# A change to a kernel

A Trainium2 kernel in Tile. Each change is traced through the code before it is run; then its result is given, and at the end why.

## The inputs

From the reference program:

~~~python
D_MODEL = 1024
BATCH = 1
SEQ = 256
DEPTH = 2
CHUNK = 64
MEM_LEN = 256
Q_BLOCK = 128
N_MIXERS = 2
DA_HEADS = 6
DA_HEAD_DIM = 64
DA_WIDTH = DA_HEADS * 2 * DA_HEAD_DIM
HG_HEADS = 6
HG_KEY_DIM = 128
HG_VAL_DIM = 128
HG_KEY_WIDTH = HG_HEADS * HG_KEY_DIM
HG_VAL_WIDTH = HG_HEADS * HG_VAL_DIM
MEM_HEADS = 4
MEM_HEAD_DIM = 64
MEM_WIDTH = MEM_HEADS * MEM_HEAD_DIM
MIX_WIDTH = DA_WIDTH + MEM_WIDTH
D_FF_DENSE = 2816
N_EXPERTS = 8
TOP_K = 2
D_FF_EXPERT = 3584
EPS = 1e-6
MASK_VALUE = -1e30
N_A = (DEPTH + 1) // 2
N_B = DEPTH // 2
kernel_name = "hybrid_diffattn_hgrn2_moe_trunk"
F32 = jnp.float32
_drawn_inputs = setup_inputs
def setup_inputs(seed: int = 0) -> dict:
    key = jax.random.key(seed)
    ks = iter(jax.random.split(key, 40))
    D = D_MODEL
    res = (2.0 * DEPTH) ** -0.5
    def nrm(shape, scale):
        return jax.random.normal(next(ks), shape, F32) * scale
    def gain(shape):
        return 1.0 + 0.02 * jax.random.normal(next(ks), shape, F32)
    return {
        "x": nrm((BATCH, SEQ, D), 1.0),
        "mem": nrm((BATCH, MEM_LEN, D), 1.0),
        "a_norm_mix": gain((N_A, D)),
        "a_w_in": nrm((N_A, D, 3 * DA_WIDTH + MEM_WIDTH), D ** -0.5),
        "a_lam_q1": nrm((N_A, DA_HEAD_DIM), 0.1),
        "a_lam_k1": nrm((N_A, DA_HEAD_DIM), 0.1),
        "a_lam_q2": nrm((N_A, DA_HEAD_DIM), 0.1),
        "a_lam_k2": nrm((N_A, DA_HEAD_DIM), 0.1),
        "a_subln": gain((N_A, 2 * DA_HEAD_DIM)),
        "a_mem_norm": gain((N_A, D)),
        "a_w_mem_kv": nrm((N_A, D, 2 * MEM_WIDTH), D ** -0.5),
        "a_w_out": nrm((N_A, MIX_WIDTH, D), MIX_WIDTH ** -0.5 * res),
        "b_norm_mix": gain((N_B, D)),
        "b_w_in": nrm((N_B, D, 2 * HG_KEY_WIDTH + 2 * HG_VAL_WIDTH + MEM_WIDTH), D ** -0.5),
        "b_lb_logits": nrm((N_B, HG_KEY_WIDTH), 0.5),
        "b_out_norm": gain((N_B, HG_VAL_DIM)),
        "b_mem_norm": gain((N_B, D)),
        "b_w_mem_kv": nrm((N_B, D, 2 * MEM_WIDTH), D ** -0.5),
        "b_w_out": nrm((N_B, HG_VAL_WIDTH + MEM_WIDTH, D), (HG_VAL_WIDTH + MEM_WIDTH) ** -0.5 * res),
        "dense_norm": gain((N_A, D)),
        "dense_w_gate_up": nrm((N_A, D, 2 * D_FF_DENSE), D ** -0.5),
        "dense_w_down": nrm((N_A, D_FF_DENSE, D), D_FF_DENSE ** -0.5 * res),
        "moe_norm": gain((N_B, D)),
        "moe_router": nrm((N_B, D, N_EXPERTS), D ** -0.5),
        "moe_w_gate_up": nrm((N_B, N_EXPERTS, D, 2 * D_FF_EXPERT), D ** -0.5),
        "moe_w_down": nrm((N_B, N_EXPERTS, D_FF_EXPERT, D), D_FF_EXPERT ** -0.5 * res),
        "final_norm": gain((D,)),
    }
def setup_inputs(seed=0):
    import zlib
    import numpy as np
    out = dict(_drawn_inputs(seed))
    spreads = {}
    factors = {'a_lam_k1': 3.43,
     'a_lam_q2': 3.707,
     'a_subln': 7.065,
     'a_mem_norm': 8.0,
     'b_norm_mix': 4.832,
     'b_out_norm': 24.296,
     'b_mem_norm': 27.337,
     'dense_norm': 4.795,
     'moe_norm': 11.164,
     'final_norm': 7.884}
    for name, (base, spread) in spreads.items():
        noise = np.random.default_rng([zlib.crc32(name.encode()), seed]).standard_normal(out[name].shape)
        drawn = base * np.exp(spread * noise) if base else spread * noise
        out[name] = __import__('jax').numpy.asarray(drawn.astype(out[name].dtype))
    for name, factor in factors.items():
        out[name] = (out[name] * factor).astype(out[name].dtype)
    return out
~~~

## The kernel

This version passes the check below. Parts that the changes do not touch are left out, as marked.

~~~python
import math
from contextlib import ExitStack
import numpy as np
import concourse.bass as bass
import concourse.tile as tile
from concourse import mybir
from concourse._compat import with_exitstack
F32 = mybir.dt.float32
F32R = mybir.dt.float32r
I32 = mybir.dt.int32
AF = mybir.ActivationFunctionType
ALU = mybir.AluOpType
AX = mybir.AxisListType
P = 128
D = 1024
S = 256
M = 256
KB = D // P
NH = 6
DW = 768
MH = 4
MD = 64
FFD = 2816
NE = 8
FFE = 3584
NJ = FFE // 512
CAP = 128
EPS = 1e-6
LAM0 = 0.8 - 0.6 * float(np.exp(-0.3 * 0))
SLOPES = [float(np.float32(2.0 ** (-8.0 * (i + 1) / NH))) for i in range(NH)]
BIG = 1e32
TINY = 2.0 ** -63
TW = 2048
C_ID, C_UP, C_ONE, C_IOTA, C_END = 0, 128, 256, 384, 512
T_DIST, T_END = 0, 384
R_SUB, R_ON, R_LAM, R_END = 0, 128, 256, 512
G_A, G_AM, G_D, G_B, G_BM, G_COLS = range(6)
RAW, RAW2, HL = 3, 8, 3
SB = 4
NT = 10 + 4 + 4 + 33 + 13 + 4
def _consts():
    c = np.zeros((P, C_END), np.float32)
    i = np.arange(P)
    c[:, C_ID:C_ID + P] = np.eye(P)
    c[:, C_UP:C_UP + P] = i[:, None] < i[None, :]
    c[:, C_ONE:C_ONE + P] = 1.0
    c[:, C_IOTA:C_IOTA + P] = i[None, :]
    t = np.zeros((P, T_END), np.float32)
    k = np.arange(S)
    for off, q0, nk in ((0, 0, 128), (128, 128, 256)):
        q = q0 + i
        d = np.abs(q[:, None] - k[None, :nk]).astype(np.float32)
        t[:, off:off + nk] = np.where(k[None, :nk] // 64 <= q[:, None] // 64, d, BIG)
    u = np.zeros((P, 9, P), np.float32)
    msk = np.zeros((P, 7, 64), np.int32)
    for l in range(8):
        b = 1 << l
        for tl in range(1 + (l == 7)):
            for col in range(P):
                g = tl * P + col
                mid = g // (2 * b) * (2 * b) + b
                tau = tl * P + i
                if g >= mid:
                    u[:, l + tl, col] = (tau >= mid) & (tau <= g)
                else:
                    u[:, l + tl, col] = (tau > g) & (tau < mid)
        if l < 7:
            n = np.arange(64)
            msk[:, l] = (i[:, None] // (2 * b) == n[None, :] // b) & (i[:, None] % (2 * b) < b)
    return c, t, u.reshape(P, 9 * P), msk.reshape(P, 7 * 64)
def _kb(w, c0, n=256):
    return w[:, c0:c0 + n].reshape(KB, P, n).transpose(1, 0, 2)
def _stream(i):
    out = []
    def add(a):
        out.append(np.ascontiguousarray(a).reshape(P, TW))
    aw, bw = i["a_w_in"][0], i["b_w_in"][0]
    kv = [i["a_w_mem_kv"][0], i["b_w_mem_kv"][0]]
# ... lines 79 to 87 stand in the diff
    for t in range(4):
        add(_kb(i["a_w_out"][0], 256 * t))
    gu, dn = i["dense_w_gate_up"][0], i["dense_w_down"][0]
    for f in range(FFD // 256):
        add(_kb(gu, 256 * f))
        add(_kb(gu, FFD + 256 * f))
        if f > 0:
            add(dn[256 * (f - 1):256 * f].reshape(2, P, D).transpose(1, 0, 2))
    add(dn[FFD - 256:].reshape(2, P, D).transpose(1, 0, 2))
    for c0 in (768, 1024, 1280, 2304, 2560, 2816, 3072, 0, 256, 512, 1536, 1792, 2048):
        add(_kb(bw, c0))
    for t in range(4):
        add(_kb(i["b_w_out"][0], 256 * t))
    gu, dn = i["moe_w_gate_up"][0], i["moe_w_down"][0]
    units = [(e, j) for e in range(NE) for j in range(NJ)]
    def down(e, j):
        for h in range(2):
            add(dn[e, 512 * j:512 * j + 512, 512 * h:512 * h + 512].reshape(4, P, 512).transpose(1, 0, 2))
    for e, j in units:
        for base in (0, FFE):
            for h in range(2):
                add(gu[e, 512 * h:512 * h + 512, base + 512 * j:base + 512 * j + 512].reshape(4, P, 512).transpose(1, 0, 2))
        down(e, j)
    return np.stack(out)
class Weights:
    def __init__(self, nc, wts, pool, order, side=None):
        self.nc, self.wts, self.order, self.side = nc, wts, order, side
        self.pool, self.more = pool, None
        self.loads = self.splits = self.used = self.turn = 0
        self.raw, self.ready, self.late = [], [], []
        self.limit = self.fine = len(order)
    def load(self, parts=1):
        if self.loads >= len(self.order):
            return
        if self.more is None or self.turn % (RAW + RAW2) < RAW:
            raw = self.pool.tile([P, TW], F32, tag="raw", bufs=RAW, name="raw")
        else:
            raw = self.more.tile([P, TW], F32, tag="raw2", bufs=RAW2, name="raw2")
        self.turn += 1
        w = TW // parts
        self.raw.append(raw)
        src = self.wts[self.order[self.loads]]
        self.loads += 1
        return [lambda c=c: self.nc.sync.dma_start(raw[:, c:c + w], src[:, c:c + w]) for c in range(0, TW, w)]
    def cut(self, n):
        return 1 if n < self.fine else 2 if n < len(self.order) - 1 else 4
    def issue(self):
        for dma in self.load(self.cut(self.loads)) or ():
            dma()
    def pieces(self, parts):
        while self.loads <= self.splits:
            self.issue()
        raw = self.raw.pop(0)
        hi = self.pool.tile([P, TW], F32R, tag="hi", bufs=HL, name="hi")
        lo = self.pool.tile([P, TW], F32R, tag="lo", bufs=HL, name="lo")
        self.splits += 1
        self.ready.append((hi, lo))
        w = TW // parts
        def first(c):
            self.nc.scalar.activation(hi[:, c:c + w], raw[:, c:c + w], AF.Copy)
        def rest(c):
            self.nc.vector.tensor_tensor(out=lo[:, c:c + w], in0=raw[:, c:c + w], in1=hi[:, c:c + w].bitcast(F32), op=ALU.subtract)
# ... lines 150 to 152 left out
    def split(self, parts=1):
        if self.splits >= len(self.order):
            return
        for first, rest in self.pieces(parts):
            first()
            if self.side is not None and parts == 1:
                self.late.append(rest)
                self.side.after(3, self.catch_up)
            else:
                rest()
# ... lines 163 to 165 left out
    def next(self, held=0):
        while self.splits < min(self.used - held + HL, self.limit):
            self.split(self.cut(self.splits))
# ... lines 169 to 174 left out
        self.todo, self.n, self.at, self.base = [], 0, 0, 0
    def phase(self):
        self.base = self.at
    def add(self, pos, fn, *args):
        self.after(self.base + pos - self.at, fn, *args)
# ... lines 180 to 193 left out
def trunk(ctx, tc, xT_in, memT_in, wts, gcols, grows, rows, lbl, router, cst_in, tab_in, u_in, msk_in, out):
    nc = tc.nc
    V, A, T, G = nc.vector, nc.scalar, nc.tensor, nc.gpsimd
# ... lines 197 to 199 left out
    wp = ctx.enter_context(pool("wp", "left"))
    main = ctx.enter_context(pool("main", "left"))
    ps = ctx.enter_context(tc.tile_pool(name="ps", bufs=1, space=bass.MemoryType.PSUM))
    ctx.enter_context(tc.manual_schedule())
    def pa():
        return ps.tile([P, 512], F32, tag="a", bufs=3, name="pa")
    def pb():
        return ps.tile([P, 512], F32, tag="b", bufs=2, name="pb")
    def pc():
        return ps.tile([P, 512], F32, tag="c", bufs=3, name="pc")
    side = Side()
    W = Weights(nc, wts, wp, list(range(NT + NE * NJ * 6)), side)
# ... lines 212 to 218 left out
    W.order[NT:] = moe_order
    def mm3(o, sh, sl, mh, ml, first, last):
        T.matmul(o, lhsT=sh, rhs=mh, start=first, stop=False)
        T.matmul(o, lhsT=sh, rhs=ml, start=False, stop=False)
        T.matmul(o, lhsT=sl, rhs=mh, start=False, stop=last)
    def split(hi, lo, src):
        A.activation(hi, src, AF.Copy)
        V.tensor_tensor(out=lo, in0=src, in1=hi.bitcast(F32), op=ALU.subtract)
    def v2(o):
        return o.rearrange("p (a b) -> p a b", a=2)
    def rstd_of(ss, n, width):
        m = main.tile([P, 4], F32, name="meansq", bufs=4)
        r = main.tile([P, 4], F32, name="rstd", bufs=8)
        V.tensor_scalar(m[:, :width], ss, 1.0 / n, EPS, op0=ALU.mult, op1=ALU.add)
        G.tensor_tensor(out=r[:, :width], in0=m[:, :width], in1=nhalf[:, :width], op=ALU.pow)
        return r
    def scaled_blocks(hi, lo, xT, gi, ks):
        for k in ks:
            gk = gc[:, gi * KB + k:gi * KB + k + 1]
            A.activation(hi[:, k], xT[:, k], AF.Copy, scale=gk)
            V.scalar_tensor_tensor(lo[:, k], xT[:, k], gk, hi[:, k].bitcast(F32), op0=ALU.mult, op1=ALU.subtract)
    class Norm:
        def __init__(self):
            self.sq = {}
        def square(self, xT, ks):
            n = ks[0] // 2
            self.sq[n] = t1.tile([P, 2, S], F32, name="sq", bufs=3)
            A.activation(self.sq[n], xT[:, ks[0]:ks[0] + 2], AF.Square)
        def sum(self, ks):
            n = ks[0] // 2
            if n:
                V.tensor_tensor(out=self.sq[n], in0=self.sq[n], in1=self.sq[n - 1], op=ALU.add)
        def reduce(self):
            self.o = pc()
            for h in range(2):
                for i in range(2):
                    T.matmul(self.o[:, i:i + 1], lhsT=self.sq[KB // 2 - 1][:, h, i * P:(i + 1) * P], rhs=one,
                             start=h == 0 and i == 0, stop=h == 1 and i == 1)
        def rsqrt(self):
            self.r = rstd_of(self.o[:, 0:2], D, 2)
        def diag(self):
            self.dg = t1.tile([P, 2, P], F32, name="dg")
            for i in range(2):
                V.tensor_scalar(self.dg[:, i], ident, self.r[:, i:i + 1], None, op0=ALU.mult)
        def spread(self):
            o = pc()
            T.matmul(o[:, :S], lhsT=cst[:, C_ONE:C_ONE + P], rhs=self.dg.rearrange("p a b -> p (a b)"), start=True, stop=True)
            self.row = t1.tile([P, S], F32, name="row", bufs=2)
            A.activation(self.row, o[:, :S], AF.Copy)
        def blocks(self, at, xT, ks):
            side.after(at, self.square, xT, ks)
            side.after(at + 2, self.sum, ks)
        def plan(self, at, diag=5, spread=7):
            for d, fn in ((0, self.reduce), (2, self.rsqrt), (diag, self.diag), (spread, self.spread)):
                side.after(at + d, fn)
    def hilo():
        return (main.tile([P, KB, S], F32R, tag="hh", name="hh"), main.tile([P, KB, S], F32R, tag="hl", name="hl"))
    ALLK = tuple(range(KB))
    def group(o, act, w, tok, b, ks, first, last):
        hh, hl = act
        wh, wl = w
        for n, k in enumerate(ks):
# ... lines 281 to 288 left out
    def taken(held=0):
        return tuple(t.rearrange("p (k n) -> p k n", k=KB) for t in W.next(held))
    def product(act, tok):
        w = taken()
        o = v2(pa())
        for b in range(2):
            group(o, act, w, tok, b, ALLK, True, True)
        return o
    def products_staged(act, tok, stages, n):
        ws = [taken(m) for m in range(n)]
        os = [v2(pa()) for _ in range(n)]
        for m, ks in enumerate(stages):
# ... lines 301 to 304 left out
    def times_row(dst, o, row):
        V.tensor_tensor(out=dst, in0=o, in1=row.unsqueeze(1).to_broadcast([P, 2, S]), op=ALU.mult)
    def times_col(dst, o, r):
        for i in range(2):
            A.activation(dst[:, i], o[:, i], AF.Copy, scale=r[:, i:i + 1])
    def transposed(hi, lo, m, k2):
        o = pc()
        for k in range(2):
            for i in range(2):
                c = (2 * k2 + k) * P
                T.transpose(out=o[:, k * S + i * P:k * S + i * P + P], in_=m[:, i, c:c + P], identity=ident)
        split(hi[:, 2 * k2:2 * k2 + 2].rearrange("p a b -> p (a b)"),
              lo[:, 2 * k2:2 * k2 + 2].rearrange("p a b -> p (a b)"), o)
    class Softmax:
# ... lines 319 to 326 left out
        def exps(self):
            self.r = self.pl.tile([P, 4], F32, name="sm", bufs=4)
            n = 0
            for src in self.srcs:
                for m in range(src.shape[1]):
                    A.activation(self.s[:, n], src[:, m], AF.Exp, bias=self.mx[:, n:n + 1], scale=self.scale,
                                 accum_out=self.r[:, n:n + 1])
# ... lines 334 to 336 left out
    class MemAttention(Softmax):
        def __init__(self, pl, nb, banks, i, mixed):
            self.pl, self.nb, self.banks, self.i, self.mixed, self.pT, self.om = pl, nb, banks, i, mixed, {}, {}
        def scores(self, qm, km):
            i = self.i
            self.o = [self.banks(), self.banks()]
            for h2 in range(2):
                for hh in range(2):
                    rs = slice(hh * MD, hh * MD + MD)
                    T.matmul(self.o[hh][:, h2 * M:(h2 + 1) * M], lhsT=qm[rs, h2, i * P:(i + 1) * P], rhs=km[rs, h2],
                             start=True, stop=True)
        def maximum(self):
            s = self.pl.tile([P, MH, M], F32, tag="s", bufs=self.nb, name="sm_s")
            self.maxima(self.pl, s, [v2(self.o[0]), v2(self.o[1])], MD ** -0.5)
        def turn(self, hh):
            pt = pc()
            for h2 in range(2):
                for m in range(2):
                    n = h2 * 2 + m
                    T.transpose(out=pt[:, n * P:(n + 1) * P], in_=self.s[:, hh * 2 + h2, m * P:(m + 1) * P], identity=ident)
            self.pT[hh] = self.pl.tile([P, 4, P], F32, name="pT", bufs=2)
            A.activation(self.pT[hh].rearrange("p a b -> p (a b)"), pt, AF.Copy)
        def values(self, hh, vm):
            om = pc()
            for h2 in range(2):
                h = h2 * 2 + hh
                for m in range(2):
                    T.matmul(om[:, h2 * MD:(h2 + 1) * MD], lhsT=self.pT[hh][:, h2 * 2 + m], rhs=vm[:, m, h * MD:(h + 1) * MD],
                             start=m == 0, stop=m == 1)
            self.om[hh] = om
        def scaled(self, hh):
            V.tensor_tensor(out=self.mixed[:, self.i, DW:].rearrange("p (h2 hh d) -> p h2 hh d", h2=2, hh=2)[:, :, hh],
                            in0=self.om[hh][:, :P].rearrange("p (h d) -> p h d", h=2),
                            in1=self.r[:, 2 * hh:2 * hh + 2].unsqueeze(2).to_broadcast([P, 2, MD]), op=ALU.mult)
        def plan(self, at, qm, km, vm):
            side.add(at, self.scores, qm, km)
            side.add(at + 2, self.maximum)
            side.add(at + 5, self.exps)
            side.add(at + 9, self.invert)
            for hh in range(2):
                side.add(at + 9 + 2 * hh, self.turn, hh)
                side.add(at + 12 + 2 * hh, self.values, hh, vm)
                side.add(at + 13 + 2 * hh, self.scaled, hh)
    t1s = ExitStack()
    t1 = t1s.enter_context(pool("t1", "right"))
    gc = keep.tile([P, G_COLS * KB], F32, name="gc")
    xT = main.tile([P, KB, S], F32, tag="xT", name="xT")
    cst = keep.tile([P, C_END], F32, name="cst")
    rw = t1.tile([P, R_END], F32, name="rw")
    ident = cst[:, C_ID:C_ID + P]
    nhalf = keep.tile([P, 4], F32, name="nhalf")
    V.memset(nhalf, -0.5)
    ready = keep.tile([P, 1], F32, name="ready")
    A.activation(ready, nhalf[:, 0:1], AF.Exp)
    one = keep.tile([P, 1], F32, name="one")
    V.memset(one, 1.0)
    memT = keep.tile([P, KB, S], F32, tag="x", name="memT")
    nc.sync.dma_start(gc, gcols)
    with pool("ta", "right") as ta:
        tab = ta.tile([P, T_END], F32, name="tab")
        for h, dma in enumerate(W.load(4)):
            nc.sync.dma_start(xT[:, 2 * h:2 * h + 2], xT_in[:, 2 * h:2 * h + 2])
            dma()
        for n in range(2):
            for dma in W.load(4):
                dma()
        nc.sync.dma_start(cst, cst_in)
        act = hilo()
        for q, (first, rest) in enumerate(W.pieces(4)):
# ... lines 406 to 424 stand in the diff
        qT = ta.tile([P, 6, S], F32, name="qT")
        kT = ta.tile([P, 6, S], F32, name="kT")
        vt = ta.tile([P, 2, DW], F32, name="vt")
        qm = ta.tile([P, 2, S], F32, name="qm")
        mixed = t1.tile([P, 2, D], F32, tag="mixed", name="mixed")
        def scalars():
            ljunk = ta.tile([P, 64], F32, name="ljunk")
            for n in range(2):
                a = rw[:, R_LAM + n * 128:R_LAM + n * 128 + 64]
                b = rw[:, R_LAM + n * 128 + 64:R_LAM + n * 128 + 128]
                V.scalar_tensor_tensor(ljunk, a, 1.0, b, op0=ALU.mult, op1=ALU.mult, accum_out=lam[:, n:n + 1])
            A.activation(lam[:, 0:2], lam[:, 0:2], AF.Exp)
            V.scalar_tensor_tensor(lam[:, 2:3], lam[:, 1:2], -LAM0, lam[:, 0:1], op0=ALU.add, op1=ALU.subtract)
            V.tensor_scalar(sub, rw[:, R_SUB:R_SUB + P], 1.0 - LAM0, None, op0=ALU.mult)
        def lower():
            V.tensor_tensor(out=lb[:, 0], in0=lg, in1=lg, op=ALU.subtract)
            A.activation(lb[:, 0], lb[:, 0], AF.Exp)
            V.reciprocal(out=lb[:, 1], in_=lb[:, 0])
            V.tensor_tensor(out=lb[:, 0], in0=lb[:, 0], in1=lb[:, 1], op=ALU.mult)
            V.tensor_tensor(out=lb[:, 1], in0=lb[:, 0], in1=lb[:, 0], op=ALU.subtract)
            V.tensor_scalar(lb[:, 2], lb[:, 1], -1.0, 1.0, op0=ALU.mult, op1=ALU.add)
        class DiffAttention(Softmax):
            def __init__(self, t, i):
                self.t, self.i, self.nk = t, i, P * (i + 1)
            def scores(self):
                t, i, nk = self.t, self.i, self.nk
                self.o = [pb(), pb()]
                for h in range(2):
                    c = slice(h * nk, h * nk + nk)
                    for m in range(2):
                        rs = slice(m * 64, m * 64 + 64)
                        T.matmul(self.o[m][:, c], lhsT=qT[rs, 2 * t + h, i * P:(i + 1) * P], rhs=kT[rs, 2 * t + h, :nk],
                                 start=True, stop=True)
            def biased(self):
                t, i, nk = self.t, self.i, self.nk
                tb = tab[:, 0:128] if i == 0 else tab[:, 128:384]
                s = ta.tile([P, 4, S], F32, tag="s", bufs=SB, name="s")[:, :, :nk]
                for h in range(2):
                    for m in range(2):
                        V.scalar_tensor_tensor(s[:, 2 * h + m], tb, -8.0 * SLOPES[2 * t + h],
                                               self.o[m][:, h * nk:h * nk + nk], op0=ALU.mult, op1=ALU.add)
                self.maxima(ta, s, [s], 0.125)
            def combine(self):
                s, r = self.s, self.r
                self.invert()
                rl = ta.tile([P, 4], F32, name="rl", bufs=2)
                V.tensor_scalar(rl, r, lam[:, 2:3], None, op0=ALU.mult)
                for h in range(2):
                    V.tensor_scalar(s[:, 2 * h + 1], s[:, 2 * h + 1], rl[:, 2 * h + 1:2 * h + 2], None, op0=ALU.mult)
                    V.scalar_tensor_tensor(s[:, 2 * h], s[:, 2 * h], r[:, 2 * h:2 * h + 1], s[:, 2 * h + 1],
                                           op0=ALU.mult, op1=ALU.add)
            def turn(self):
                i, nk = self.i, self.nk
                pt = pc()
                for h in range(2):
                    for k in range(i + 1):
                        n = h * (i + 1) + k
                        T.transpose(out=pt[:, n * P:(n + 1) * P], in_=self.s[:, 2 * h, k * P:(k + 1) * P], identity=ident)
                self.aT = ta.tile([P, 2 * i + 2, P], F32, name=f"aT{i}", bufs=3)
                A.activation(self.aT, pt[:, :2 * nk].rearrange("p (a b) -> p a b", a=2 * i + 2), AF.Copy)
            def values(self):
                t, i = self.t, self.i
                self.o = pc()
                for h in range(2):
                    c = (2 * t + h) * P
                    for k in range(i + 1):
                        T.matmul(self.o[:, h * P:(h + 1) * P], lhsT=self.aT[:, h * (i + 1) + k], rhs=vt[:, k, c:c + P],
                                 start=k == 0, stop=k == i)
                self.ss = ta.tile([P, 2], F32, name="ss2", bufs=3)
                junk = ta.tile([P, P], F32, name="junk")
                for h in range(2):
                    A.activation(junk, self.o[:, h * P:(h + 1) * P], AF.Square, accum_out=self.ss[:, h:h + 1])
            def rms(self):
                self.r2 = rstd_of(self.ss, P, 2)
            def norm(self):
                t, i = self.t, self.i
                for h in range(2):
                    V.scalar_tensor_tensor(mixed[:, i, (2 * t + h) * P:(2 * t + h + 1) * P], self.o[:, h * P:(h + 1) * P],
                                           self.r2[:, h:h + 1], sub, op0=ALU.mult, op1=ALU.mult)
            def plan(self, p, v):
                i = self.i
                for pos, fn in ((p, self.scores), (p + 2, self.biased), (p + 5 + 2 * i, self.exps),
                                (p + 9 + 3 * i, self.combine), (p + 12 + 4 * i, self.turn), (v, self.values),
                                (v + 3, self.rms), (v + 6, self.norm)):
                    side.add(pos, fn)
        ma = [None, None]
        kmv = [[kp.tile([P, 2, M], F32, name=f"{c}{n}") for c in ("km", "vm")] for n, kp in ((0, ta), (1, t1))]
        def mem_scaled(n, ks):
            if ma[n] is None:
# ... lines 514 to 531 stand in the diff
            times_row((qT, kT)[n % 2][:, n // 2 * 2:n // 2 * 2 + 2], os[n] if n < 3 else product(act, False), nx.row)
# ... lines 533 to 544 stand in the diff
    with pool("td", "right") as td:
        nd = Norm()
        act = (td.tile([P, KB, S], F32R, name="dh"), td.tile([P, KB, S], F32R, name="dl"))
        def residual(t, o):
            ks = (2 * t, 2 * t + 1)
            V.tensor_tensor(out=xT[:, ks[0]:ks[0] + 2], in0=o, in1=xT[:, ks[0]:ks[0] + 2], op=ALU.add)
            scaled_blocks(*act, xT, G_D, ks)
            nd.blocks(1, xT, ks)
        os = products_staged(oact, False, ((0, 1, 2, 3), (6, 7), (4, 5)), 1)
        for t in range(4):
            residual(t, os[t] if t < 1 else product(oact, False))
        side.phase()
        nd.plan(7, 4, 8)
        def ff(first=False):
            sg = td.tile([P, 2, S], F32, name="sg", bufs=2)
            if first:
                og, ou = products_staged(act, False, ((0, 1, 2, 3, 4, 5), (6, 7)), 2)
                times_row(sg, og, nd.row)
                A.activation(sg, sg, AF.Silu)
            else:
                times_row(sg, product(act, False), nd.row)
                side.after(2, A.activation, sg, sg, AF.Silu)
                ou = product(act, False)
            up = td.tile([P, 2, S], F32, name="up", bufs=2)
            times_row(up, ou, nd.row)
            V.tensor_tensor(out=up, in0=up, in1=sg, op=ALU.mult)
            ah = td.tile([P, 2, S], F32R, name="ah", bufs=2)
            al = td.tile([P, 2, S], F32R, name="al", bufs=2)
            split(ah, al, up)
            return ah, al
        def ff_down(n, a):
            wh, wl = (t.rearrange("p (f n) -> p f n", f=2) for t in W.next())
            last = n == FFD // 256 - 1
            for c in range(KB):
                for f in range(2):
                    mm3(acc[c // 2][:, c % 2 * S:(c % 2 + 1) * S], wh[:, f, c * P:(c + 1) * P], wl[:, f, c * P:(c + 1) * P],
                        a[0][:, f], a[1][:, f], n == 0 and f == 0 and c % 2 == 0, last and f == 1 and c % 2 == 1)
                side.tick()
                if last and c % 2:
                    settle(c // 2)
        act_b = hilo()
        nb = Norm()
        def settle(c):
            ks = (2 * c, 2 * c + 1)
            sl = xT[:, 2 * c:2 * c + 2]
            V.tensor_tensor(out=sl, in0=v2(acc[c]), in1=sl, op=ALU.add)
            scaled_blocks(*act_b, xT, G_B, ks)
            nb.blocks(8 - c, xT, ks)
        prev = ff(True)
        acc = [pb(), pb(), pc(), pc()]
        for n in range(1, FFD // 256):
            cur = ff()
            ff_down(n - 1, prev)
            prev = cur
        ff_down(FFD // 256 - 1, prev)
        act = act_b
        side.phase()
        nb.plan(14, 4, 8)
    with pool("th", "right") as th:
        uc = th.tile([P, 9, P], F32R, name="uc")
        G.dma_start(uc, u_in.rearrange("p (l t) -> p l t", l=9))
        msk = th.tile([P, 7, 64], I32, name="msk")
# ... lines 607 to 610 left out
        qm = th.tile([P, 2, S], F32, name="qm")
# ... lines 612 to 615 left out
        def forget(t, o):
            fz = th.tile([P, 2, S], F32, name="fz")
            times_row(fz, o, nb.row)
            sl = slice(2 * t, 2 * t + 2)
            def gates():
                A.activation(sig[:, sl], fz, AF.Sigmoid)
                A.activation(kT[:, sl], fz, AF.Sigmoid, scale=-1.0)
# ... lines 623 to 628 left out
        def output_gate(t, o):
            for i in range(2):
                A.activation(gs[:, i, 2 * t:2 * t + 2].rearrange("p h t -> p (h t)"), o[:, i], AF.Sigmoid,
# ... lines 632 to 641 left out
        def logs():
            for h in range(NH):
                A.activation(sig[:, h], sig[:, h], AF.Ln, bias=lb[:, 1, h:h + 1], scale=lb[:, 2, h:h + 1])
        def turn_logs(h2):
            o = pc()
# ... lines 647 to 650 left out
            split(fh[:, :, 2 * h2:2 * h2 + 2], fl[:, :, 2 * h2:2 * h2 + 2], o.rearrange("p (i h t) -> p i h t", i=2, h=2))
        def turn_x(i, k4):
            o = pc()
            for k in range(4):
                T.transpose(out=o[:, k * P:(k + 1) * P], in_=xT[:, 4 * k4 + k, i * P:(i + 1) * P], identity=ident)
            A.activation(x[:, i, k4 * 512:(k4 + 1) * 512], o, AF.Copy)
        class Hgrn:
# ... lines 658 to 660 left out
            def decay(self, n):
                if n == 0:
                    self.e = [main.tile([P, 4, 2, 2, P], F32, tag="xT", name="e0")]
# ... lines 664 to 667 left out
                o = pb()
                for c0, c1, l0 in ((0, 4, 0),) if l4 == 0 else (((0, 4, 4),) if i == 0 else ((0, 3, 4), (3, 4, 8))):
                    rhs = uc[:, l0:l0 + c1 - c0].rearrange("p l t -> p (l t)")
                    ov = o[:, c0 * P:c1 * P]
                    T.matmul(ov, lhsT=fh[:, i, h], rhs=rhs, start=True, stop=False)
                    T.matmul(ov, lhsT=fl[:, i, h], rhs=rhs, start=False, stop=True)
                A.activation(self.e[l4][:, :, hh, i], o.rearrange("p (l t) -> p l t", l=4), AF.Exp)
            def qk(self):
                return (t[:, 2 * self.g:2 * self.g + 2].rearrange("p h t -> p (h t)") for t in (qT, kT))
            def diagonal(self):
                q2, k2 = self.qk()
                self.at = th.tile([P, 4, P], F32, name="att", bufs=2)
                o = pc()
                for n in range(4):
                    T.matmul(o[:, n * P:(n + 1) * P], lhsT=k2[:, n * P:(n + 1) * P], rhs=q2[:, n * P:(n + 1) * P],
# ... lines 683 to 685 left out
            def decayed(self, l):
                b = 1 << l
                q2, k2 = self.qk()
# ... lines 689 to 695 left out
                V.tensor_tensor(out=part(z, 0), in0=part(k2, 0), in1=part(el, 0), op=ALU.mult)
                self.z[l] = z, za
            def level(self, l):
                z, za = self.z[l]
                self.o[l] = o = pc()
# ... lines 701 to 708 left out
            def merge(self, l):
# ... lines 710 to 715 left out
                else:
                    self.a7 = th.tile([P, 2, P], F32, name="a7")
                    A.activation(self.a7, v2(o[:, :2 * P]), AF.Copy)
            def outer(self):
                o = self.ov = pc()
                for hh in range(2):
                    h = 2 * self.g + hh
                    vh = [vt[:, i, h * P:(h + 1) * P] for i in range(2)]
# ... lines 724 to 727 left out
                self.ss = th.tile([P, 4], F32, name="ss4", bufs=2)
                junk = t1.tile([P, P], F32, tag="dg", name="junk")
                for n in range(4):
                    A.activation(junk, o[:, n * P:(n + 1) * P], AF.Square, accum_out=self.ss[:, n:n + 1])
            def rms(self):
                self.r = rstd_of(self.ss, P, 4)
            def norm(self):
                for n in range(4):
                    i, h = n // 2, 2 * self.g + n % 2
                    V.scalar_tensor_tensor(mixed[:, i, h * P:(h + 1) * P], self.ov[:, n * P:(n + 1) * P], self.r[:, n:n + 1],
                                           gs[:, i, h], op0=ALU.mult, op1=ALU.mult)
            def plan(self, at, step, out_at):
                for n in range(8):
                    side.add(at + n, self.decay, n)
                side.add(at + 5, self.diagonal)
                for l in range(8):
                    p0 = at + 7 + int(step * l)
                    side.add(p0, self.decayed, l)
                    side.add(p0 + 2, self.level, l)
                    side.add(p0 + 3, self.merge, l)
                side.add(out_at, self.outer)
                side.add(out_at + 2, self.rms)
                side.add(out_at + 5, self.norm)
# ... lines 751 to 759 left out
        for g, (p0, v0) in enumerate(((62, 90), (75, 98), (88, 109))):
            hg[g].plan(p0, 1.4, v0)
        first, second = products_staged(act, False, ((0, 1, 2, 3), (4, 5), (6, 7)), 2)
        third = product(act, False)
# ... lines 764 to 767 left out
        mixed = t1.tile([P, 2, D], F32, tag="mixed", name="mixed")
        gs = th.tile([P, 2, NH, P], F32, name="gs")
        for t in range(3):
            output_gate(t, product(act, True))
        times_row(qm, product(act, False), nb.row)
        for i in range(2):
            MemAttention(th, 2, pa, i, mixed).plan(57 + 8 * i, qm, *kmv[1])
        for t in range(3):
            times_row(qT[:, 2 * t:2 * t + 2], product(act, False), nb.row)
        vt = th.tile([P, 2, DW], F32, tag="sg", name="vt")
        for t in range(3):
            times_col(vt[:, :, t * 256:(t + 1) * 256], product(act, True), nb.r)
        side.run(side.base + 107)
        oact = hilo()
        for k2 in (3, 0, 1):
            transposed(*oact, mixed, k2)
# ... lines 784 to 789 left out
        transposed(*oact, mixed, 2)
# ... lines 791 to 794 left out
    W.more = ctx.enter_context(pool("raw2", "right"))
    W.turn = RAW
    for _ in range(RAW2):
        W.issue()
    xgh = main.tile([P, 2, D], F32R, tag="xT", name="xgh")
    xgl = mo.tile([P, 2, D], F32R, name="xgl")
    ss = mo.tile([P, 2, 4], F32, name="ss8")
    o_lg = pb()
# ... lines 803 to 807 left out
    A.activation(count_by.rearrange("p a b -> p (a b)"), cst[:, C_UP:C_UP + 2 * P], AF.Copy)
# ... lines 809 to 812 left out
        V.tensor_tensor(out=xs, in0=o[:, ts_], in1=xs, op=ALU.add)
        xg = scaled[t, tb] = mo.tile([P, 2, 256], F32, tag="ahm", name="xg", bufs=3)
        V.tensor_tensor(out=xg[:, ts_], in0=xs, in1=grow[:, cs_].unsqueeze(1).to_broadcast([P, len(tb), 256]), op=ALU.mult)
    def route_turn(t, tb):
        o = pc()
# ... lines 818 to 823 left out
        A.activation(xgT[:, :, ts_], o.rearrange("p (k i n) -> p k i n", k=2, i=2)[:, :, ts_], AF.Copy)
        turned[t, tb] = xgT
    def route_split(t, tb):
        cs_ = slice(t * 256, (t + 1) * 256)
        ts_ = slice(tb[0], tb[-1] + 1)
        split(xgh[:, ts_, cs_], xgl[:, ts_, cs_], scaled[t, tb][:, ts_])
# ... lines 830 to 835 left out
    def squares(t):
        cs_ = slice(t * 256, (t + 1) * 256)
        junk = mo.tile([P, 512], F32, tag="sgm", bufs=2, name="junk")[:, :256]
        for i in range(2):
            A.activation(junk, x[:, i, cs_], AF.Square, accum_out=ss[:, i, t:t + 1])
    turned, scaled = {}, {}
    for t in range(4):
# ... lines 843 to 846 left out
        elif t < 3:
            o = product(oact, True)
# ... lines 849 to 864 left out
    W.split()
# ... lines 866 to 874 left out
    V.tensor_tensor(out=eq, in0=lj, in1=le, op=ALU.is_equal)
    V.tensor_tensor(out=gt, in0=lj, in1=le, op=ALU.is_gt)
    V.tensor_tensor(out=eq, in0=eq, in1=low.unsqueeze(1).to_broadcast([P, 2, NE, NE]), op=ALU.mult)
    V.tensor_tensor(out=gt, in0=gt, in1=eq, op=ALU.add)
    V.tensor_reduce(out=rank, in_=gt, axis=AX.X, op=ALU.add)
    V.tensor_scalar(sel_r, rank, 1.5, None, op0=ALU.is_lt)
    o = pc()
# ... lines 882 to 887 left out
    class Gather:
        def __init__(self, e, pos, cr):
            self.e, self.pos, self.cr = e, pos, cr
        def onehot(self):
# ... lines 892 to 894 left out
            self.x = main.tile([P, 2, KB, P], F32R, tag="hh" if self.e % 2 == 0 else "hl", name="xs")
            self.t = {}
        def rows(self, q):
            o = pc()
# ... lines 899 to 903 left out
            A.activation(self.t[q], o[:, :256], AF.Copy)
        def turn(self, q):
            o = pc()
            for k in range(2):
                T.transpose(out=o[:, k * P:(k + 1) * P], in_=self.t[q][:, k * P:(k + 1) * P], identity=ident)
            split(self.x[:, 0, 2 * q:2 * q + 2].rearrange("p a b -> p (a b)"),
# ... lines 910 to 915 left out
        def scales(self):
            o = pc()
# ... lines 918 to 923 left out
            A.activation(self.gT, v2(o[:, :2 * P]), AF.Copy)
            self.cs = mo.tile([P, 2], F32, name="cs", bufs=2)
            A.activation(self.cs, o[:, 2 * P:2 * P + 2], AF.Copy)
# ... lines 927 to 933 left out
    W.catch_up()
# ... lines 935 to 937 left out
    o2 = pc()
# ... lines 939 to 941 left out
    V.tensor_reduce(out=s2, in_=ss, axis=AX.X, op=ALU.add)
    rx = rstd_of(s2, D, 2)
    mx = mo.tile([P, 2], F32, name="mxm")
    V.tensor_reduce(out=mx, in_=lg, axis=AX.X, op=ALU.max)
    comb = mo.tile([P, 2, NE], F32, name="comb")
    den = mo.tile([P, 2], F32, name="den")
    V.tensor_tensor(out=comb, in0=lg, in1=mx.unsqueeze(2).to_broadcast([P, 2, NE]), op=ALU.subtract)
    for i in range(2):
        A.activation(comb[:, i], comb[:, i], AF.Exp, scale=rx[:, i:i + 1])
    V.tensor_tensor(out=comb, in0=comb, in1=sel, op=ALU.mult)
    V.tensor_reduce(out=den, in_=comb, axis=AX.X, op=ALU.add)
    V.reciprocal(out=den, in_=den)
    V.tensor_tensor(out=den, in0=den, in1=rx[:, 0:2], op=ALU.mult)
    V.tensor_tensor(out=cr[:, :, :, 0], in0=comb, in1=den.unsqueeze(2).to_broadcast([P, 2, NE]), op=ALU.mult)
    V.tensor_tensor(out=cr[:, :, :, 1], in0=sel, in1=rx[:, 0:2].unsqueeze(2).to_broadcast([P, 2, NE]), op=ALU.mult)
    most = mo.tile([P, 1], F32, name="most")
    mosti = mo.tile([P, 1], I32, name="mosti")
    V.tensor_reduce(out=most, in_=o2[:, :NE], axis=AX.X, op=ALU.max)
# ... lines 960 to 964 left out
    class Unit:
# ... lines 966 to 971 left out
        def silu(self):
            self.sg = mo.tile([P, 512], F32, name="sgm", bufs=2)
            A.activation(self.sg, self.og, AF.Silu, scale=self.ga.cs[:, 1:2])
# ... lines 975 to 980 left out
        def turn(self):
            o = pc()
# ... lines 983 to 985 left out
            split(*(t.rearrange("p a b -> p (a b)") for t in self.a), o)
        def down(self, c, w):
            if self.j == 0:
                self.y.append(pb())
# ... lines 990 to 993 left out
    class Scatter:
        def __init__(self, ga, y):
            self.ga, self.y, self.s = ga, y, {}
        def split(self, c):
            self.s[c] = mo.tile([P, 512], F32R, tag="ahm", bufs=3, name="yh"), mo.tile([P, 512], F32R, tag="alm", bufs=3, name="yl")
            split(*self.s[c], self.y[c])
        def add(self, c, i):
            yh, yl = self.s[c]
            o = pc()
            T.matmul(o, lhsT=self.ga.gT[:, i], rhs=yh, start=True, stop=False)
            T.matmul(o, lhsT=self.ga.gT[:, i], rhs=yl, start=False, stop=True)
            sl = x[:, i, c * 512:(c + 1) * 512]
            V.tensor_tensor(out=sl, in0=o, in1=sl, op=ALU.add)
        def split_half(self, n):
            self.s[2 + n] = yh, yl = tuple(mo.tile([P, 512], F32R, tag=t, bufs=3, name="y2")[:, :256] for t in ("ahm", "alm"))
            split(yh, yl, self.y[1][:, n * 256:n * 256 + 256])
        def add_half(self, n):
            yh, yl = self.s[2 + n]
            o = v2(pc())
# ... lines 1013 to 1018 left out
    def squares_of(c, w, n):
        junk = mo.tile([P, 512], F32, tag="sgm", bufs=2, name="junk")[:, :w]
        for i in range(2):
            if n < 2:
                A.activation(junk, x[:, i, c:c + w], AF.Square, accum_out=ssf[:, i, n:n + 1])
            else:
                V.scalar_tensor_tensor(junk, x[:, i, c:c + w], 1.0, x[:, i, c:c + w], op0=ALU.mult, op1=ALU.mult,
                                       accum_out=ssf[:, i, n:n + 1])
    def experts(W, pos, cr, ga):
        prev, scat = None, None
        for e in range(NE):
            y = []
            gn = Gather(e + 1, pos, cr) if e + 1 < NE else None
            for j in range(NJ):
                u = Unit(ga, j, y)
                last = e == NE - 1 and j == NJ - 1
                if last:
                    W.limit -= 3
                if gn is not None and j == 3:
                    gn.onehot()
                for h in range(2):
                    u.gate(h, W.next())
# ... lines 1041 to 1050 left out
                for h in range(2):
                    u.up(h, W.next())
# ... lines 1053 to 1057 left out
                if last:
                    W.limit += 1
                if prev is not None:
                    for c in range(2):
                        prev.down(c, W.next())
                        if last and c == 0:
                            u.turn()
                            W.limit += 2
                        if prev.j == NJ - 1:
                            if c == 0:
                                scat = Scatter(prev.ga, prev.y)
                            scat.split(c)
# ... lines 1070 to 1074 left out
        prev.down(0, W.next())
        scat = Scatter(prev.ga, prev.y)
        scat.split(0)
        prev.down(1, W.next())
# ... lines 1079 to 1086 left out
    W.side = None
    W.fine = len(W.order) - 8
    grow = mo.tile([P, D], F32, name="grow")
    nc.sync.dma_start(grow, bass.AP(tensor=grows.tensor, offset=grows.offset + D, ap=[[0, P], [1, D]]))
    experts(W, pos, cr, g0)
# ... lines 1092 to 1094 left out
        V.tensor_scalar(pos, pos, float(CAP), None, op0=ALU.subtract)
# ... lines 1096 to 1100 left out
    res = main.tile([P, 2, D], F32, tag="xT", name="res")
    s2 = mo.tile([P, 2], F32, name="s2")
    V.tensor_reduce(out=s2, in_=ssf, axis=AX.X, op=ALU.add)
# ... lines 1104 to 1109 left out
def kernel(**inputs):
# ... lines 1111 to 1115 left out
    arrays = {
        "xT": f(i["x"][0].T.reshape(KB, P, S).transpose(1, 0, 2)),
        "memT": f(i["mem"][0].T.reshape(KB, P, S).transpose(1, 0, 2)),
        "wts": _stream(i),
        "gcols": np.concatenate([i[n][0].reshape(KB, P).T for n in ("a_norm_mix", "a_mem_norm", "dense_norm", "b_norm_mix",
# ... lines 1121 to 1125 left out
        "router": f(i["moe_router"][0].reshape(KB, P, NE).transpose(1, 0, 2)),
# ... lines 1127 to 1136 left out
~~~

## The check

Each version is built for the chip and then run in the instruction-level simulator with its race detector on. The run must end, and the outputs must be finite and agree with the reference within bounds. A version can fail by a data race, a semaphore race, a deadlock, NaN or inf, wrong values, a read of memory that it has not written, or a refusal by the build. The simulator fills memory that was never written with NaN and refuses most reads of bytes that still belong to an earlier tile. Tile gives a tile its slot at its first write; tiles of one tag take their slots in the order in which the code first writes them, while other ready work may be reordered; a deadlock over slots is found when the kernel is built.

## Change 1, to the kernel above

~~~diff
--- before.py
+++ after.py
@@ -79,9 +79,11 @@
     for t in range(3):
         add(_kb(aw, 256 * t))
         add(_kb(aw, 768 + 256 * t))
+    add(_kb(aw, 1536))
+    add(_kb(aw, 2304))
     for t in range(2):
         add(_kb(kv[0], 256 * t))
-    for c0 in (2304, 1536, 1792, 2048):
+    for c0 in (1792, 2048):
         add(_kb(aw, c0))
     for t in range(2):
         add(_kb(kv[1], 256 * t))
@@ -406,19 +408,19 @@
             scaled_blocks(*act, xT, G_A, (2 * q, 2 * q + 1))
             first()
             rest()
+        W.split(4)
         nc.sync.dma_start(tab, tab_in)
         nc.sync.dma_start(rw, bass.AP(tensor=rows.tensor, offset=rows.offset, ap=[[0, P], [1, R_END]]))
+        nx, nm = Norm(), Norm()
+        for k in range(0, KB, 2):
+            nx.square(xT, (k, k + 1))
+            nx.sum((k, k + 1))
+        W.split(4)
         nc.sync.dma_start(memT, memT_in)
         lg = t1.tile([P, NH], F32, name="lg")
         nc.sync.dma_start(lg, lbl)
         wr = keep.tile([P, KB, NE], F32, name="wr")
         nc.sync.dma_start(wr, router)
-        W.split(4)
-        nx, nm = Norm(), Norm()
-        for k in range(0, KB, 2):
-            nx.square(xT, (k, k + 1))
-            nx.sum((k, k + 1))
-        W.split(4)
         lam = ta.tile([P, 4], F32, name="lam")
         lb = t1.tile([P, 3, NH], F32, name="lb")
         sub = ta.tile([P, P], F32, name="sub")
@@ -514,18 +516,18 @@
                 ma[n] = ta.tile([P, KB, S], F32R, name="mh"), ta.tile([P, KB, S], F32R, name="ml")
             scaled_blocks(*ma[n], memT, (G_AM, G_BM)[n], ks)
         for k in range(0, KB, 2):
-            nm.blocks(24 + k, memT, (k, k + 1))
+            nm.blocks(38 + 3 * k // 2, memT, (k, k + 1))
         nx.plan(13, 5, 9)
-        nm.plan(36, 6, 14)
+        nm.plan(52, 5, 10)
         side.add(25, scalars)
         side.add(27, lower)
-        for u, p0 in enumerate((26, 34, 42, 50, 58, 66)):
-            DiffAttention(u // 2, u % 2).plan(p0, 82 + 8 * (u // 2) + 2 * (u % 2))
-        for n, p0 in ((0, 34), (1, 74)):
-            for k in range(0, KB, 2):
-                side.add(p0 + 2 * k, mem_scaled, n, (k, k + 1))
+        for u, v0 in enumerate((62, 64, 90, 92, 98, 100)):
+            DiffAttention(u // 2, u % 2).plan(26 + 10 * u, v0)
+        for k in range(0, KB, 2):
+            side.add(41 + 3 * k, mem_scaled, 0, (k, k + 1))
+            side.add(81 + 2 * k, mem_scaled, 1, (k, k + 1))
         for i in range(2):
-            MemAttention(ta, SB, pb, i, mixed).plan(77 + 7 * i, qm, *kmv[0])
+            MemAttention(ta, SB, pb, i, mixed).plan(83 + 7 * i, qm, *kmv[0])
         pairs = tuple((k, k + 1) for k in range(0, KB, 2))
         os = [products_staged(act, False, pairs, 1)[0] for _ in range(2)] + [product(act, False)]
         for n in range(6):
@@ -533,12 +535,15 @@
         def mem_kv(n):
             times_row(kmv[n][0], product(ma[n], False), nm.row)
             times_col(kmv[n][1], product(ma[n], True), nm.r)
+        def values(t):
+            times_col(vt[:, :, t * 256:(t + 1) * 256], product(act, True), nx.r)
+        values(0)
+        times_row(qm, product(act, False), nx.row)
         mem_kv(0)
-        times_row(qm, product(act, False), nx.row)
-        for t in range(3):
-            times_col(vt[:, :, t * 256:(t + 1) * 256], product(act, True), nx.r)
+        values(1)
+        values(2)
         oact = hilo()
-        for k2, p0 in ((0, 95), (1, 101), (3, 104), (2, 108)):
+        for k2, p0 in ((0, 97), (1, 102), (3, 107), (2, 109)):
             side.add(p0, transposed, *oact, mixed, k2)
         mem_kv(1)
         side.run()
~~~

### Trace

1. Hunks in order.
 - `_stream`: column blocks 1536 and 2304 of `aw` move ahead of the `kv[0]` pair; `for c0 in (1792, 2048)` follows it.
 - Prologue: one `W.split(4)` and the `nx.square`/`nx.sum` loop move ahead of the `memT`, `lg`, `wr` DMAs (tags `sq`, `raw`, `hi`, `lo`).
 - Side plan: new positions for `nm.blocks`, `nm.plan`, the six `DiffAttention` units, `mem_scaled` and `MemAttention` (PSUM tags `b` and `c`, SBUF tags `s`, `aT0`, `aT1`, `mh`, `ml`).
 - Product order: `values(0)`, `qm`, `mem_kv(0)`, `values(1)`, `values(2)`; `transposed` at 97, 102, 107, 109 (tag `c`).

2. Does the stream still match its readers? The new stream is six q/k blocks, 1536, 2304, kv0 0 and 256, 1792, 2048, then kv1. The readers are six q/k products, `values(0)` (1536), `qm` (2304), `mem_kv(0)` (two), `values(1)`, `values(2)`, `mem_kv(1)`. The count is 6+2+2+2+2 = 14, the `10 + 4` in `NT`. The orders agree one by one.

3. Prologue. Three loads stand before `W.pieces(4)`, with `RAW` = 3. Splits 0, 1 and 2 pop them and fill `hi`/`lo` slots 0 to 2 (`HL = 3`). With `parts` 4, `split` runs `rest()` at once. `square` reads `xT`, loaded earlier, and `sq` has 3 buffers, with `sum` n needing only n and n-1. Nothing here reads `memT`, so its later DMA is harmless.

4. Tick scale. `group` has its tick lines left out. The previous value positions 82, 90, 98 against blocks finishing as products 10, 11, 12 give 8 ticks per product, and 14 products give 112. New ends: `values(0)` 56, `qm` 64, km0 72, vm0 80, `values(1)` 88, `values(2)` 96.

5. Are data written, in program order, before their readers?
 - Unit 0 scores at 26, after `times_row` for n=0,1 near 24. Units 2 and 4 score at 46 and 66, after n=3 (32) and n=5 (48).
 - Values run at 62/64, 90/92, 98/100, after 56, 88, 96.
 - Mem blocks square at 38, 41, 44, 47 and sum two ticks later; reduce 52, rsqrt 54, diag 57, spread 62; `nm.row` is first read near 72.
 - `mem_scaled` 0 at 41, 47, 53, 59 precedes 64. `mem_scaled` 1 at 81, 85, 89, 93 starts after the last read of `ma[0]` near 80 and ends before 96.
 - `scores` of memory at 83 and 90 follows km0 and `qm`; values at 95 follow vm0.
 Every reader here has a writer earlier in the code.

6. `mixed` before `transposed`. k2=0 needs norms 68, 70; k2=1 needs 96, 98; k2=3 needs `scaled` up to 105, at 107; k2=2 needs 104, 106, at 109. All hold. `oact = hilo()` comes after the last read of `act` by `values(2)`.

7. Slots of tag `s` (4): units hold 28-38, 38-52, 48-58, 58-72, 68-78, 78-92; memory holds 85-94 and 92-101. The most is three. `aT0` turns at 38, 58, 78, `aT1` at 52, 72, 92, three buffers each, three tiles each. Tag `b` (2) holds scores p to p+2: the last are 76-78, 83-85, 90-92, with no overlap.

8. Tag `c`, `bufs=3`. Long holders from 62 on are `self.o = pc()` of a unit, from v until `norm` at v+6, and `om`, from `values` until `scaled` one tick later.
 - First trips, 62-70: units 0 and 1 hold two, and `spread` at 62 takes one that its activation frees. That fits.
 - Middle, 90-98: u2 (90-96), u3 (92-98); turns at 92 and 94 are the third; `om` at 95 is the third until 96; `om` at 97 joins u3; u4 at 98 makes at most three.
 - Last: u4 (98-104), u5 (100-106). The second `MemAttention` starts at 83+7 = 90, so `turn` is at 99 (second slot) and 101 (third slot), each freed by its own activation, `values(0)` at 102, `scaled(0)` at 103.

9. What else falls at 102? `(1, 102)` places `transposed(..., 1)` there, and it begins with `o = pc()`. Would `transposed` run before `values(0)`? The body of `Side.after` is left out; the visible `self.n` counter suggests ties go by insertion, and the memory plan is added well before the `transposed` loop. So at 102 the live tiles are u4.o, u5.o and `om`, and `transposed` asks for a fourth bank of tag `c`.

10. Can one be released meanwhile? The three releases are `scaled(0)` at 103, u4 `norm` at 104 and u5 `norm` at 106, all VectorE instructions. In front of them in the code stands the VectorE half of `split` in `transposed`, `V.tensor_tensor(out=lo, in0=src, ...)`. It reads the bank that the transposes are to write. So TensorE waits for a slot, the VectorE subtract waits for TensorE, and the releasing VectorE instructions are behind the subtract. The Trainium skill's PSUM page describes VectorE's queue as strict FIFO, so nothing passes on the engine itself.

11. Would the builder move `scaled(0)` ahead? Other ready work may be reordered in general, but the kernel enters `tc.manual_schedule()`, which points to the written order being kept. Its inner rule is not visible. The previous plan for comparison: `transposed` at 101 met only u4 and u5, and `om` ended at 99. It kept to three slots at each place checked there. The fourth holder is therefore new.

12. Remaining: `rstd` has 8 buffers for nx, nm and six units, which fits. `dg` is used 18-22 and 57-62, without overlap. 104 runs u4's `norm` and the second `om`; with u5 that is at most three.

13. Weighing: streams, data order and SBUF slots close. The one fault found is the cycle on tag `c` at position 102: `om`, two unit outputs and the `transposed` bank need four slots of three, with the release queued behind the waiter on VectorE. It depends on insertion order in ties and on the written order being kept. The forecast is a deadlock over slots, found when the kernel is built.

Verdict before the run: it deadlocks (chance of passing: 30 in 100).

### Result

The version deadlocked.

~~~text
DeadlockException: Deadlock detected!
Tile pc_1352 (needed by I-1353, InstMatmult from kernel.py::317) is waiting for a slot of tag 'c' of pool 'ps' (bufs=3); all of that tag's slots are held by pc_1284, pc_1315, pc_1347.
Tile raw_1417 (needed by I-1418, InstDMACopy from kernel.py::133) is waiting for a slot of tag 'raw' (without tag= or offset=, a tile's tag is its name) of pool 'wp' (bufs=3); all of that tag's slots are held by raw_1062, raw_1157, raw_1307.
If the tiles on a line above must be live at the same time, raise bufs= for their tag or give some of them another tag.
  line 1138, in kernel: with tile.TileContext(nc) as tc:
~~~

## Trying a fix

Steps 9 and 10 found it: `pc_1352` is the bank of `transposed` at 102. `pc_1347`, four matmuls earlier, is the `om` from `values(0)`; `pc_1284` and `pc_1315` are likely the outputs of units 4 and 5. `transposed` needs a position before that `om`.

~~~diff
--- before.py
+++ after.py
@@ -544,5 +544,5 @@
         values(2)
         oact = hilo()
-        for k2, p0 in ((0, 97), (1, 102), (3, 107), (2, 109)):
+        for k2, p0 in ((0, 97), (1, 101), (3, 107), (2, 109)):
             side.add(p0, transposed, *oact, mixed, k2)
         mem_kv(1)
~~~

At 101 units 4 and 5 hold two banks, and `turn(1)` releases its own through a ScalarE copy. `transposed` takes the third and frees it by its split, before `om` at 102 asks. Its inputs, the norms at 96 and 98, are complete. Tie order no longer matters there. Later positions reach three banks at most; the remaining risk is a second fault that the build had not yet reached. Chance of passing: 88 in 100.

The patched version passed the check.

The run confirms that position 101 clears the build; the patched version was not run on a chip. It cures the fault for the check and gives up one number of the new plan, with no order added. "`transposed` needs a position before that `om`" is too strict: 103, once `scaled(0)` has read it, also meets only two holders, if ties go by insertion. Why ties fell so at 102 rests on left-out lines.

## Why change 1 failed

The rule, from the code and the message, is that a tag with `bufs=3` serves a fourth live tile only after a release, and here each release stood on VectorE behind the subtract that waited for the new bank. The stalled load of tag `raw` is likely a consequence.

Before the change the second `MemAttention` was planned at 84, so its last `om` ended at 84+13+2 = 99. `transposed` at 101 then met only the two unit outputs. The change moved both sides: `om` to 102 and `transposed` onto it.

On a chip. The build stops while the instructions are being ordered, so no program exists and nothing reaches a chip.

The trace in hindsight. Two steps hold small errors that do not touch the verdict. Step 1 says that one `W.split(4)` moves ahead of the `memT`, `lg` and `wr` DMAs, but in the diff both do. Step 7 ends the memory scores' hold on tag `b` at p+2, but `exps` at p+5 still reads `self.srcs`, which for memory are likely those PSUM banks. The holds are then 83 to 88 and 90 to 95, which still do not overlap. The memory `s` tile is likely first written by `exps` too, so step 7's starts at 85 and 92 are three ticks early and its count of three is one too high.

Step 9 decided it, with step 10 supplying the VectorE order. Step 9 rested on the left-out body of `Side.after` for ties, and step 11 on a guess about `tc.manual_schedule()`. The result fits both, and the patched version, which moves only that one position, passed. Step 11's comparison with the older plan also holds.

No second fault was named, and none showed in the run of the patched version.

To carry over. When a change moves positions in a hand-placed schedule, list for each tag every tile live at each position, ties included, against `bufs`. Then check that no release that a full tag needs stands, on its engine, behind an instruction that itself waits for the new tile.
